# A change to a kernel

A Trainium2 kernel in Tile for eight cores. Each change is traced through the code before it is run; then its result is given, and at the end why.

## The inputs

From the reference program:

~~~python
D_MODEL = 1024
BATCH = 1
SEQ = 128
DEPTH = 2
DEC_BATCH = 1
DEC_SEQ = 512
PAST_LEN = 128
GRID_W = 64
N_HEADS = 16
N_KV_HEADS = 4
HEAD_DIM = D_MODEL // N_HEADS
AXIS_DIM = HEAD_DIM // 2
ROPE_THETA = 10000.0
Q_BLOCK = 128
N_ATTN_LAYERS = (DEPTH + 1) // 2
N_CONV_LAYERS = DEPTH // 2
CONV_W = 3
PEER_HEADS = 8
N_KEYS = 128
N_EXPERTS = N_KEYS * N_KEYS
D_KEY = 256
D_KEY_HALF = D_KEY // 2
PEER_TOPK = 16
TOK_BLOCK = 128
N_MOD = 6
EPS = 1e-6
kernel_name = "hybrid_dit_gqa_shortconv_peer_step"
_drawn_inputs = setup_float32
def setup_float32(seed: int = 0) -> dict:
    key = jax.random.key(0)
    ks = jax.random.split(key, 24)
    f32 = jnp.float32
    D = D_MODEL
    nrm = lambda k, shape, s: jax.random.normal(k, shape, f32) * s
    qkv_cols = (N_HEADS + 2 * N_KV_HEADS) * HEAD_DIM
    return {
        "x_prompt": nrm(ks[0], (BATCH, SEQ, D), 1.0),
        "x_sample": nrm(ks[1], (DEC_BATCH, DEC_SEQ, D), 1.0),
        "cache_k": nrm(ks[2], (DEC_BATCH, N_ATTN_LAYERS, PAST_LEN, N_KV_HEADS, HEAD_DIM), 1.0),
        "cache_v": nrm(ks[3], (DEC_BATCH, N_ATTN_LAYERS, PAST_LEN, N_KV_HEADS, HEAD_DIM), 1.0),
        "c": nrm(ks[4], (DEC_BATCH, D), 1.0),
        "c_ctx": nrm(ks[5], (D,), 1.0),
        "w_ada": nrm(ks[6], (DEPTH, D, N_MOD * D), 0.5 * D ** -0.5),
        "b_ada": nrm(ks[7], (DEPTH, N_MOD * D), 0.02),
        "norm_mix": 1.0 + nrm(ks[8], (DEPTH, D), 0.02),
        "norm_ffn": 1.0 + nrm(ks[9], (DEPTH, D), 0.02),
        "norm_final": 1.0 + nrm(ks[10], (D,), 0.02),
        "w_qkv": nrm(ks[11], (N_ATTN_LAYERS, D, qkv_cols), D ** -0.5),
        "q_gain": 1.0 + nrm(ks[12], (N_ATTN_LAYERS, HEAD_DIM), 0.02),
        "k_gain": 1.0 + nrm(ks[13], (N_ATTN_LAYERS, HEAD_DIM), 0.02),
        "w_o": nrm(ks[14], (N_ATTN_LAYERS, N_HEADS * HEAD_DIM, D), (N_HEADS * HEAD_DIM) ** -0.5),
        "w_bcx": nrm(ks[15], (N_CONV_LAYERS, D, 3 * D), D ** -0.5),
        "conv_w": nrm(ks[16], (N_CONV_LAYERS, CONV_W, D), CONV_W ** -0.5),
        "conv_b": nrm(ks[17], (N_CONV_LAYERS, D), 0.02),
        "w_conv_out": nrm(ks[18], (N_CONV_LAYERS, D, D), D ** -0.5),
        "w_pq": nrm(ks[19], (DEPTH, D, PEER_HEADS * D_KEY), D ** -0.5),
        "sub_keys": nrm(ks[20], (DEPTH, PEER_HEADS, 2, N_KEYS, D_KEY_HALF), D_KEY_HALF ** -0.5),
        "u_exp": nrm(ks[21], (DEPTH, N_EXPERTS, D), D ** -0.5),
        "v_exp": nrm(ks[22], (DEPTH, N_EXPERTS, D), PEER_HEADS ** -0.5),
    }
def setup_float32(seed=0):
    import zlib
    import numpy as np
    out = dict(_drawn_inputs(seed))
    spreads = {}
    factors = {'cache_k': 5.233,
     'cache_v': 4.45,
     'norm_mix': 2.99,
     'norm_ffn': 4.348,
     'norm_final': 8.329,
     'q_gain': 8.0,
     'k_gain': 2.833,
     'conv_b': 27.588}
    for name, (base, spread) in spreads.items():
        noise = np.random.default_rng([zlib.crc32(name.encode()), seed]).standard_normal(out[name].shape)
        drawn = base * np.exp(spread * noise) if base else spread * noise
        out[name] = __import__('jax').numpy.asarray(drawn.astype(out[name].dtype))
    for name, factor in factors.items():
        out[name] = (out[name] * factor).astype(out[name].dtype)
    return out
def setup_inputs():
    return {k: jnp.asarray(v).astype(jnp.bfloat16) for k, v in setup_float32(0).items()}
~~~

## The kernel

This version passes the check below. Parts that the changes do not touch are left out, as marked.

~~~python
from contextlib import ExitStack
import numpy as np
import ml_dtypes
import concourse.bass as bass
import concourse.tile as tile
from concourse import mybir
from concourse.kernels.custom_comms.mesh import (
    tile_mesh_allgather_device,
    tile_mesh_alltoall_device,
    tile_mesh_reducescatter_device,
)
F32 = mybir.dt.float32
BF = mybir.dt.bfloat16
I32 = mybir.dt.int32
U16 = mybir.dt.uint16
ACTF = mybir.ActivationFunctionType
OP = mybir.AluOpType
AX = mybir.AxisListType
GROUPS = [list(range(8))]
CORES = ("core_a", "core_b", "hbm")
EPS = 1e-6
TL, TS, TP = 80, 64, 16
BLOCKS = [(0, 1, 16), (1, 1, 8), (2, 1, 5), (3, 1, 4), (4, 1, 3), (5, 3, 2), (8, 8, 1)]
NC_ = 50
def input_shard_spec():
    return {
        "x_prompt": (None, CORES, None),
        "x_sample": (None, CORES, None),
        "w_ada": (None, None, CORES),
        "b_ada": (None, CORES),
        "u_exp": (None, CORES, None),
        "v_exp": (None, CORES, None),
    }
def const_tables():
    bf = ml_dtypes.bfloat16
    eye = np.eye(128, dtype=np.float32)
# ... lines 37 to 47 left out
    iota = np.tile(np.arange(128, dtype=np.float32), (128, 1))
# ... lines 49 to 65 left out
class K:
    pass
def kernel(tc, ins, outs):
    with ExitStack() as es:
        body(es, tc, ins, outs)
def body(es, tc, ins, outs):
    nc = tc.nc
    mm = nc.tensor.matmul
    cb_np, tab_np, ci_np = const_tables()
    cb_d = nc.inline_tensor(cb_np, name="cbtab")
    tab_d = nc.inline_tensor(tab_np, name="ropetab")
    ci_d = nc.inline_tensor(ci_np, name="citab")
    const = es.enter_context(tc.sbuf_pool(name="const", bufs=1))
    wp = es.enter_context(tc.sbuf_pool(name="wp", bufs=8))
    act2 = es.enter_context(tc.sbuf_pool(name="act2", bufs=2))
    psb = es.enter_context(tc.psum_pool(name="psb", bufs=2))
    pss = es.enter_context(tc.psum_pool(name="pss", bufs=2))
    def big(shape, dt=F32):
        return psb.tile(shape, dt, tag="big", name="big")
    def small(shape, dt=F32, tag=None):
        if tag is not None:
            return pss.tile(shape, dt, tag=tag, name="sm")
        flip[0] ^= 1
        return pss.tile(shape, dt, tag="sm" if flip[0] or fix[0] else "su", name="sm")
    def pu_tile(shape, dt):
        return pss.tile(shape, dt, tag="su", name="su")
    flip, fix = [0], [0]
    nc.scalar.preload_act_table(ACTF.Silu)
    rows = const.tile([96, 128], BF, name="rows")
    rows_c = const.tile([16, 128], BF, name="rows_c")
    nc.sync.dma_start(out=rows_c[0:8, :], in_=ins["c"][:, :].rearrange("a (r p) -> (a r) p", p=128))
    nc.sync.dma_start(out=rows_c[8:16, :], in_=ins["c_ctx"][:].rearrange("(r p) -> r p", p=128))
    cb = const.tile([128, 6, 128], BF, name="cb")
    nc.sync.dma_start(out=cb[:], in_=cb_d[:, :].rearrange("p (a b) -> p a b", a=6))
    eye, onesm, blkm, rotm, iota, iota1 = (cb[:, i, :] for i in range(6))
    wada = {}
    def load_wada(l, after=None):
        wada[l] = []
        for kk in range(2):
            t = wp.tile([128, 4, 768], BF, tag="w", name="wada")
            if after is not None:
                hold(t[0:1, 0, 0:1], after)
            nc.sync.dma_start(
                out=t[:], in_=ins["w_ada"][l, kk * 512:kk * 512 + 512, :].rearrange("(k p) n -> p k n", p=128)
            )
            wada[l].append(t)
    xin = const.tile([80, 1024], BF, tag="skT", name="xin")
    nc.sync.dma_start(out=xin[0:64, :], in_=ins["x_sample"][0, :, :])
    nc.sync.dma_start(out=xin[64:80, :], in_=ins["x_prompt"][0, :, :])
    brow = const.tile([1, 2, 768], BF, name="brow")
    nc.sync.dma_start(out=brow[:], in_=ins["b_ada"][:, :].unsqueeze(0))
    load_wada(0)
    skn, skT = {}, {}
    early = es.enter_context(tc.sbuf_pool(name="early", bufs=1))
    utE = {0: [], 1: []}
    def u_tile(l, i):
        t = wp.tile([128, 1024], BF, tag="un", name="un", bufs=4)
        nc.sync.dma_start(out=t[:], in_=ins["u_exp"][l, i * 128:(i + 1) * 128, :])
        return t
    def u_early(l, n):
        hold_ = None
        for i in range(n):
            if i % 5 == 0:
                hold_ = early.tile([128, 5, 8, 128], BF, tag=("Gs0", "Gr0")[i // 5], name="utE")
            t = u_tile(l, i)
            pu = pu_tile([128, 8, 128], BF)
            for k in range(8):
                nc.tensor.transpose(pu[:, k, :], t[:, k * 128:(k + 1) * 128], eye)
            nc.any.tensor_copy(hold_[:, i % 5, :, :], pu[:])
            utE[l].append(hold_[:, i % 5, :, :])
    def load_sk(l, after=None):
        t = const.tile([128, 16, 128], BF, tag="skn", name="skn")
        if after is not None:
            hold(t[0:1, 0, 0:1], after)
        nc.sync.dma_start(out=t[:], in_=ins["sub_keys"][l, :, :, :, :].rearrange("h c n d -> n (h c) d"))
        skn[l] = t
    def make_skT(l):
        t = const.tile([128, 16, 128], BF, tag="skT", name="skT")
        for b in range(4):
            ps = small([128, 4, 128], BF)
            for j in range(4):
                nc.tensor.transpose(ps[:, j, :], skn[l][:, b * 4 + j, :], eye)
            nc.any.tensor_copy(t[:, b * 4:b * 4 + 4, :], ps[:])
        skT[l] = t
    def hold(t, after):
        nc.gpsimd.tensor_copy(t, after)
    def load_w(src, after=None):
        t = wp.tile([128, 8, 512], BF, tag="w", name="w")
        if after is not None:
            hold(t[0:1, 0, 0:1], after)
        nc.sync.dma_start(out=t[:], in_=src.rearrange("(k p) n -> p k n", p=128))
        return t
    eyef = const.tile([128, 128], F32, name="eyef")
    nc.vector.tensor_copy(eyef[:], eye)
    nc.vector.memset(rows[:], 0.0)
    ones2 = const.tile([1, 4], BF, name="ones2")
    nc.vector.memset(ones2[:, 0:2], 1.0)
    nc.vector.memset(ones2[:, 2:4], 0.0)
    mski = const.tile([80, 2], I32, name="mski")
    nc.vector.memset(mski[:, 0:1], -128)
    nc.vector.memset(mski[:, 1:2], -64)
    pid_s = nc.sync.partition_id()
    tab = const.tile([128, 128], F32, name="tab")
    cosb = lambda n: tab[:, 0:64].unsqueeze(1).to_broadcast([128, n, 64])
    sinb = lambda n: tab[:, 64:128].unsqueeze(1).to_broadcast([128, n, 64])
    cols = const.tile([128, 96], F32, name="cols")
    rps = small([128, 96], BF)
    nc.tensor.transpose(rps[:, 0:16], rows_c[:], eye[0:16, 0:16])
    scf = const.tile([128, 8, 2], F32, name="scf")
    nc.scalar.activation(scf[:], rps[:, 0:16].rearrange("p (c k) -> p k c", c=2), ACTF.Silu)
    tc.keep_in_program_order(nc.scalar.preload_act_table_set("natural_log_exp_and_others"))
    sc = const.tile([128, 8, 4], BF, name="sc")
# ... lines 178 to 181 left out
    def mods_send(l):
        ps = small([128, 6, 4])
        for m in range(6):
            mm(ps[:, m, :], lhsT=brow[0:1, l, m * 128:(m + 1) * 128], rhs=ones2[0:1, :], start=True, stop=False)
            for k in range(8):
                mm(ps[:, m, :], lhsT=wada[l][k // 4][:, k % 4, m * 128:(m + 1) * 128], rhs=sc[:, k, :], start=False, stop=k == 7)
        mlo = act2.tile([128, 6, 2], F32, name="mlo")
        nc.vector.tensor_copy(mlo[:], ps[:, :, 2:4])
        mcol = act2.tile([128, 6, 2], F32, name="mcol")
        nc.vector.tensor_tensor(mcol[:], ps[:, :, 0:2], mlo[:], OP.add)
        pt = small([12, 128])
        nc.tensor.transpose(pt[:], mcol[:].rearrange("p a b -> p (a b)"), eyef[:])
        mrow = act2.tile([12, 128], F32, name="mrow")
        nc.vector.tensor_copy(mrow[:], pt[:])
        mall = act2.tile([12, 8, 128], F32, name="mall", bufs=1)
        tile_mesh_allgather_device(tc, mall[:], mrow[:], "R p f -> S p R f", replica_groups=GROUPS)
        mods[l] = mall[:]
    def mods_take(l):
        mall = mods[l]
        arrived["mods"] = mall[0:1, 0, 0:1]
        pm = small([128, 8, 12])
        for r in range(8):
            nc.tensor.transpose(pm[:, r, :], mall[:, r, :], eyef[0:12, 0:12])
        md = const.tile([128, 6, 8, 2], F32, tag="md%d" % l, name="md")
        nc.vector.tensor_copy(md[:].rearrange("p a b c -> p (a b c)"), pm[:].rearrange("p a b -> p (a b)"))
        mods[l] = md
    x = const.tile([128, 8, 80], F32, name="x")
# ... lines 209 to 212 left out
    epst = const.tile([128, 1], F32, name="epst")
    nc.vector.memset(epst[:], EPS)
    def rsqrt(out, ms):
        nc.scalar.activation(out, ms, ACTF.Ln, bias=epst[:, 0:1])
        nc.scalar.activation(out, out, ACTF.Exp, scale=-0.5)
    HALVES = (slice(0, 4), slice(4, 8))
    def stats(c0=0, c1=80):
        n = c1 - c0
        sq = act2.tile([128, 8, n], BF, tag="sq", name="sq", bufs=1)
        for s in HALVES:
            nc.scalar.activation(sq[:, s, :], x[:, s, c0:c1], ACTF.Square)
        ps = small([128, n])
        for k in range(8):
            mm(ps[:], lhsT=onesm, rhs=sq[:, k, :], start=k == 0, stop=k == 7)
        rstd = act2.tile([128, n], F32, tag="rstd", name="rstd")
        rsqrt(rstd[:], ps[:])
        return rstd
    def norm(A, B, split=False, c0=0, c1=80, rstd=None):
        n = c1 - c0
        xn = act2.tile([128, 8, n], F32, tag="xn", name="xn", bufs=1)
        h = act2.tile([128, 8, n], BF, tag="h", name="h")
        for s in HALVES:
            xs = x[:, s, c0:c1]
            if B is None:
                nc.vector.tensor_tensor(xn[:, s, :], xs, A[:, s].unsqueeze(2).to_broadcast([128, 4, n]), OP.mult)
            else:
                modop(xn[:, s, :], xs, A[:, s, :], OP.mult, c0, c1)
        if rstd is None:
            rstd = stats(c0, c1)
        hl = act2.tile([128, 8, 80], BF, name="hl", bufs=1) if split else None
        for s in HALVES:
            rb = rstd[:].unsqueeze(1).to_broadcast([128, 4, n])
            if B is None:
                nc.vector.tensor_tensor(h[:, s, :], xn[:, s, :], rb, OP.mult)
                continue
            nc.vector.tensor_tensor(xn[:, s, :], xn[:, s, :], rb, OP.mult)
            if split:
                modop(xn[:, s, :], xn[:, s, :], B[:, s, :], OP.add, c0, c1)
                nc.scalar.copy(h[:, s, :], xn[:, s, :])
                nc.vector.tensor_tensor(hl[:, s, :], xn[:, s, :], h[:, s, :], OP.subtract)
            else:
                modop(h[:, s, :], xn[:, s, :], B[:, s, :], OP.add, c0, c1)
        return (h, hl) if split else h
    def segs(c0, c1):
        return [(a, b, c) for a, b, c in ((c0, min(c1, 64), 0), (max(c0, 64), c1, 1)) if a < b]
    def modop(out, in0, m, op, c0=0, c1=80):
        for a, b, c in segs(c0, c1):
            n = m.shape[1]
            i0 = in0[:, :, a - c0:b - c0]
            nc.vector.tensor_tensor(out[:, :, a - c0:b - c0], i0, m[:, :, c:c + 1].to_broadcast([128, n, b - a]), op)
# ... lines 263 to 267 left out
    nc.scalar.dma_start(out=rows[80:88, :], in_=ins["conv_b"][0, :].rearrange("(r p) -> r p", p=128))
    for half in range(2):
        nc.scalar.dma_start(out=rows[88:89, half * 64:half * 64 + 64], in_=ins["q_gain"][:, :])
        nc.scalar.dma_start(out=rows[89:90, half * 64:half * 64 + 64], in_=ins["k_gain"][:, :])
    nc.sync.dma_start(out=tab[:], in_=tab_d[bass.ds(pid_s, 1), :, :].rearrange("a p t -> (a p) t"))
    mods_send(0)
    u_early(0, 7)
    mods_take(0)
    wkv, *wqs = [load_w(ins["w_qkv"][0, :, i * 512:(i + 1) * 512], arrived["mods"]) for i in (2, 0, 1)]
    load_sk(0, arrived["mods"])
    ck = const.tile([128, 256], BF, name="ck")
    cv = const.tile([128, 256], BF, name="cv")
    nc.sync.dma_start(out=ck[:], in_=ins["cache_k"][0, 0, :, :, :].rearrange("t g d -> t (g d)"))
    nc.sync.dma_start(out=cv[:], in_=ins["cache_v"][0, 0, :, :, :].rearrange("t g d -> t (g d)"))
    ci = const.tile([80, 128 + NC_], I32, name="ci")
    nc.sync.dma_start(out=ci[:], in_=ci_d[:, :])
    iota_i, iota50_i = ci[:, 0:128], ci[:, 128:128 + NC_]
    rps2 = small([128, 96], BF)
    nc.tensor.transpose(rps2[:, 0:96], rows[0:96, :], eye[0:96, 0:96])
    nc.vector.tensor_copy(cols[:], rps2[:])
    nmix = [cols[:, 16:24], cols[:, 24:32]]
# ... lines 289 to 294 left out
    def make_ab(l, mix):
        md = mods[l]
        o = 0 if mix else 3
        nw = (nmix if mix else nffn)[l]
        a = const.tile([128, 8, 2], F32, tag="a%d%d" % (l, mix), name="a_s")
        nc.vector.scalar_tensor_tensor(
            out=a[:], in0=md[:, o + 1, :, :], scalar=1.0, in1=nw.unsqueeze(2).to_broadcast([128, 8, 2]), op0=OP.add, op1=OP.mult
        )
        return a[:], md[:, o, :, :], md[:, o + 2, :, :]
    def proj(w, lcols, rhs, ps, rhs2=None):
        for j, get in enumerate(lcols):
            for k in range(8):
                last = mm(ps[:, j, :], lhsT=get(w, k), rhs=rhs[:, k, :], start=k == 0, stop=k == 7 and rhs2 is None)
                if rhs2 is not None:
                    mm(ps[:, j, :], lhsT=get(w, k), rhs=rhs2[:, k, :], start=False, stop=k == 7)
        return last
    std4 = [lambda w, k, j=j: w[:, k, j * 128:(j + 1) * 128] for j in range(4)]
    def residual(p, G, k0, n, c0=0, c1=80):
        tmp = act2.tile([128, n, c1 - c0], F32, tag="rtmp", name="rtmp")
        modop(tmp, p, G[:, k0:k0 + n, :], OP.mult, c0, c1)
        xv = x[:, k0:k0 + n, c0:c1]
        nc.vector.tensor_tensor(xv, xv, tmp[:], OP.add)
    Am, Bm, Gm = make_ab(0, True)
    h, hl = norm(Am, Bm, split=True, rstd=rstd0)
    with ExitStack() as a_es:
        ap = a_es.enter_context(tc.sbuf_pool(name="attn", bufs=1))
        ap2 = a_es.enter_context(tc.sbuf_pool(name="attn2", bufs=2))
        pk = small([128, 2, 80])
        proj(wkv, std4[0:2], h, pk, hl)
        pvv = small([128, 2, 80])
        proj(wkv, std4[2:4], h, pvv)
        def headnorm(src, gain, dst):
            n = dst.shape[1]
            sq = ap2.tile([128, n, 80], BF, tag="hsq%d" % n, name="hsq")
            nc.scalar.activation(sq[:], src, ACTF.Square)
            ps = small([128, n, 80])
            mm(ps[:], lhsT=blkm, rhs=sq[:], start=True, stop=True)
            r = ap2.tile([128, n, 80], F32, tag="hr%d" % n, name="hr")
            rsqrt(r[:], ps[:])
            nc.vector.scalar_tensor_tensor(out=dst, in0=src, scalar=gain, in1=r[:], op0=OP.mult, op1=OP.mult)
        def split(src, hi, lo):
            nc.scalar.copy(hi, src)
            nc.vector.tensor_tensor(lo, src, hi, OP.subtract)
        def rope(qn, n):
            nh = ap2.tile([128, n, 64], BF, tag="nh%d" % n, name="nh")
            nl = ap2.tile([128, n, 64], BF, tag="nl%d" % n, name="nl")
            split(qn[:, :, 0:64], nh[:], nl[:])
            ps = small([128, n, 64])
            mm(ps[:], lhsT=rotm, rhs=nh[:], start=True, stop=False)
            mm(ps[:], lhsT=rotm, rhs=nl[:], start=False, stop=True)
            t1 = ap2.tile([128, n, 64], F32, tag="t1%d" % n, name="t1")
            t2 = ap2.tile([128, n, 64], F32, tag="t2%d" % n, name="t2")
            nc.vector.tensor_tensor(t2[:], qn[:, :, 0:64], cosb(n), OP.mult)
            nc.vector.tensor_tensor(t1[:], ps[:], sinb(n), OP.mult)
            nc.vector.tensor_tensor(qn[:, :, 0:64], t1[:], t2[:], OP.add)
        kv = ap.tile([128, 6, 80], BF, name="kv")
        nc.scalar.copy(kv[:, 4:6, :], pvv[:])
        kn = ap2.tile([128, 2, 80], F32, name="kn")
        headnorm(pk[:], kg, kn[:])
        rope(kn[:], 2)
        split(kn[:], kv[:, 0:2, :], kv[:, 2:4, :])
        KV = ap.tile([128, 8, 6, 80], BF, name="KV")
        tile_mesh_allgather_device(tc, KV[:], kv[:], "R p a t -> S p R a t", replica_groups=GROUPS)
        got = KV[0:1, 0, 0, 0:1]
        keep = arrived["kv1"] = const.tile([1, 1], BF, name="keep")[:]
        nc.gpsimd.tensor_copy(keep, got)
        wo = []
        for b in range(2):
            t = wp.tile([128, 8, 512], BF, tag="w", name="wo")
            hold(t[0:1, 0, 0:1], got)
            hold(t[64:65, 0, 0:1], KV[64:65, 0, 0, 0:1])
            src = ins["w_o"][0, :, b * 512:(b + 1) * 512].rearrange("(m a r c) n -> a c m r n", m=2, a=2, r=4)
            for a in range(2):
                for m in range(2):
                    nc.sync.dma_start(out=t[a * 64:a * 64 + 64, m * 4:m * 4 + 4, :], in_=src[a, :, m, :, :])
            wo.append(t)
        load_wada(1, got)
        qS = ap.tile([128, 2, 8, 64], BF, name="qS")
        qP = ap.tile([128, 2, 8, 16], BF, name="qP")
        for p in range(2):
            pq = small([128, 4, 80])
            wqp = ap.tile([128, 8, 512], BF, name="wqp", bufs=2)
# ... lines 377 to 382 left out
            qn = ap2.tile([128, 4, 80], F32, name="qn")
            headnorm(pq[:], qg, qn[:])
            rope(qn[:], 4)
            ts = slice(p * 4, p * 4 + 4)
            split(qn[:, :, 0:64], qS[:, 0, ts, :], qS[:, 1, ts, :])
            split(qn[:, :, 64:80], qP[:, 0, ts, :], qP[:, 1, ts, :])
        ckT = ap.tile([128, 2, 2, 128], BF, name="ckT")
        nc.gpsimd.memset(ckT[:], 0.0)
        kP = ap.tile([128, 2, 4, 8, 16], BF, name="kP")
        nc.gpsimd.memset(kP[:], 0.0)
        A2 = [slice(0, 64), slice(64, 128)]
        pc = small([128, 2, 128], BF)
        for i in range(2):
            nc.tensor.transpose(pc[:, i, :], ck[:, i * 128:i * 128 + 128], eye)
        for a, sl in enumerate(A2):
            nc.vector.tensor_copy(ckT[sl, a, :, :], pc[sl, :, :])
        make_skT(0)
        for a, sl in enumerate(A2):
            nc.vector.tensor_copy(kP[sl, a, :, :, :], KV[sl, :, 0:4, 64:80].rearrange("p r a t -> p a r t"))
        vP = ap.tile([128, 2, 8, 16], BF, name="vP")
        nc.vector.tensor_copy(vP[:], KV[:, :, 4:6, 64:80].rearrange("p r a t -> p a r t"))
        vS = ap.tile([128, 2, 8, 64], BF, name="vS")
        nc.scalar.copy(vS[:], KV[:, :, 4:6, 0:64].rearrange("p r a t -> p a r t"))
        V = ap.tile([128, 4, 2, 128], BF, name="V")
        Vp = ap.tile([128, 2, 128], BF, name="Vp")
        kf = ap.tile([128, 2, 128], BF, name="kf")
        oT = ap.tile([128, 8, 80], BF, name="oT")
        flat = lambda v: v.rearrange("p a b -> p (a b)")
        def values():
            for kt in range(4):
                pv = small([128, 2, 128], BF)
                for i in range(2):
                    nc.tensor.transpose(pv[:, i, :], flat(vS[:, i, 2 * kt:2 * kt + 2, :]), eye)
                nc.scalar.copy(V[:, kt, :, :], pv[:])
            pv = small([128, 2, 128], BF)
            for i in range(2):
                nc.tensor.transpose(pv[:, i, :], flat(vP[:, i, :, :]), eye)
            nc.scalar.copy(Vp[:], pv[:])
            pv = small([128, 2, 128])
            for m in range(2):
                for c in range(4):
                    mm(pv[:, m, :], lhsT=flat(kP[:, c // 2, 2 * (c % 2) + m, :, :]), rhs=eye, start=c == 0, stop=c == 3)
            nc.vector.tensor_copy(kf[:], pv[:])
            nc.sync.dma_start(out=outs[3][0, 0, :, :, :].rearrange("t g d -> t (g d)"), in_=flat(Vp[:]))
            nc.sync.dma_start(out=outs[2][0, 0, :, :, :].rearrange("t g d -> t (g d)"), in_=flat(kf[:]))
        def sums(mx, n):
            if n == 2:
                nc.vector.tensor_tensor(mx[:, 4:6], mx[:, 4:6], mx[:, 6:8], OP.add)
            nc.vector.reciprocal(mx[:, 4:6], mx[:, 4:6])
        class Sample:
            def __init__(self, m, rp):
                self.m, self.rp, self.t0 = m, rp, m * 4 + rp * 2
            def scores(self):
                m, t0 = self.m, self.t0
                self.S, self.C = big([128, 2, 512]), small([128, 2, 128], F32, "su")
                for a, sl in enumerate(A2):
                    S = self.S[:, a, :]
                    lq = [flat(qS[sl, c, t0:t0 + 2, :]) for c in range(2)]
                    mm(S, lhsT=lq[0], rhs=KV[sl, :, m, 0:64], start=True, stop=False)
                    mm(S, lhsT=lq[0], rhs=KV[sl, :, 2 + m, 0:64], start=False, stop=False)
                    mm(S, lhsT=lq[1], rhs=KV[sl, :, m, 0:64], start=False, stop=True)
                for a in range(2):
                    for c in range(2):
                        mm(self.C[:, a, :], lhsT=flat(qS[:, c, t0:t0 + 2, :]), rhs=ckT[:, a, m, :], start=c == 0, stop=c == 1)
            def soft_a(self):
                self.P = ap2.tile([128, 2, 640], BF, name="P")
                mx = self.mx = ap2.tile([128, 8], F32, name="mx")
                nc.vector.reduce_max(mx[:, 2:4], self.C[:], AX.X, negate=True)
                nc.vector.reduce_max(mx[:, 0:2], self.S[:], AX.X, negate=True)
                nc.vector.tensor_tensor(mx[:, 0:2], mx[:, 0:2], mx[:, 2:4], OP.min)
                for a in range(2):
                    P = self.P[:, a, :]
                    nc.scalar.activation(P[:, 0:512], self.S[:, a, :], ACTF.Exp, bias=mx[:, a:a + 1], accum_out=mx[:, 4 + a:5 + a])
                    nc.scalar.activation(P[:, 512:640], self.C[:, a, :], ACTF.Exp, bias=mx[:, a:a + 1], accum_out=mx[:, 6 + a:7 + a])
            def turn(self):
                sums(self.mx, 2)
                self.pT = []
                for a in range(2):
                    P = self.P[:, a, :]
                    nc.vector.tensor_scalar(P, P, self.mx[:, 4 + a:5 + a], None, OP.mult)
                    pT = small([128, 5, 128], BF, "sm")
                    for kt in range(5):
                        nc.tensor.transpose(pT[:, kt, :], P[:, kt * 128:(kt + 1) * 128], eye)
                    self.pT.append(pT)
            def turned(self):
                self.PT = ap2.tile([128, 2, 5, 128], BF, name="PT")
                for a in range(2):
                    nc.scalar.copy(self.PT[:, a, :, :], self.pT[a][:])
            def values(self):
                m = self.m
                po = small([128, 128], F32, "su")
                for a, sl in enumerate(A2):
                    for kt in range(5):
                        lv = V[:, kt, m, sl] if kt < 4 else cv[:, m * 128 + a * 64:m * 128 + a * 64 + 64]
                        mm(po[sl, :], lhsT=lv, rhs=self.PT[:, a, kt, :], start=kt == 0, stop=kt == 4)
                nc.vector.tensor_copy(oT[:, self.t0:self.t0 + 2, 0:64], po[:].rearrange("q (a b) -> q a b", a=2))
        class Prompt:
            def __init__(self, m):
                self.m = m
            def scores(self):
                m = self.m
                self.S = small([64, 2, 128], F32, "su")
                for a, sl in enumerate(A2):
                    for i, (cq, ckk) in enumerate(((0, 0), (0, 2), (1, 0))):
                        mm(
                            self.S[:, a, :], lhsT=flat(qP[:, cq, m * 4:m * 4 + 4, :]), rhs=flat(kP[:, a, ckk + m, :, :]),
                            start=i == 0, stop=i == 2,
                        )
            def soft_a(self):
                self.P = ap2.tile([64, 2, 128], BF, name="Pp")
                mx = self.mx = ap2.tile([64, 6], F32, name="mxp")
                nc.vector.reduce_max(mx[:, 0:2], self.S[:], AX.X, negate=True)
                for a in range(2):
                    nc.scalar.activation(self.P[:, a, :], self.S[:, a, :], ACTF.Exp, bias=mx[:, a:a + 1], accum_out=mx[:, 4 + a:5 + a])
            def turn(self):
                sums(self.mx, 1)
                self.pT = small([128, 2, 64], BF, "sm")
                for a in range(2):
                    P = self.P[:, a, :]
                    nc.vector.tensor_scalar(P, P, self.mx[:, 4 + a:5 + a], None, OP.mult)
                    nc.tensor.transpose(self.pT[:, a, :], P, eye[0:64, 0:64])
            def turned(self):
                self.PT = ap2.tile([128, 2, 64], BF, name="PTp")
                nc.scalar.copy(self.PT[:], self.pT[:])
            def values(self):
                po = small([128, 64], F32, "su")
                for a, sl in enumerate(A2):
                    mm(po[sl, :], lhsT=Vp[:, self.m, sl], rhs=self.PT[:, a, :], start=True, stop=True)
                nc.vector.tensor_copy(oT[:, self.m * 4:self.m * 4 + 4, 64:80], po[:].rearrange("q (a b) -> q a b", a=4))
        items = [Sample(0, 0), Sample(0, 1), Prompt(0), Sample(1, 0), Prompt(1), Sample(1, 1)]
        ET = mybir.EngineType
        with tc.manual_schedule(engines={ET.PE, ET.DVE, ET.Activation}):
            items[0].scores()
            items[1].scores()
            items[0].soft_a()
            values()
            for i, it in enumerate(items):
                if i + 1 < len(items):
                    items[i + 1].soft_a()
                if i + 2 < len(items):
                    items[i + 2].scores()
                it.turn()
                it.turned()
                if i > 0:
                    items[i - 1].values()
            items[-1].values()
        for b in range(2):
            pr = small([128, 4, 80])
            proj(wo[b], std4, oT, pr)
            residual(pr, Gm, b * 4, 4)
    def peer(l, Af, Bf, Gf, got, after_v=None):
        wpq = [load_w(ins["w_pq"][l, :, i * 512:(i + 1) * 512], got) for i in range(4)]
        Vt = []
        n_early = len(utE[l])
        un = [u_tile(l, i) if i >= n_early else None for i in range(16)]
        fix[0] = 1
        h = norm(Af, Bf)
        H = work.tile([128, 8, 8, 80], BF, tag="H", name="H")
        tile_mesh_allgather_device(tc, H[:], h[:], "R p k t -> S p R k t", replica_groups=GROUPS)
        ga = work.tile([128, 16, 2, 8, 40], BF, tag="ga", name="ga")
        Grs = []
        with tc.sbuf_pool(name="route%d" % l, bufs=1) as rp, tc.sbuf_pool(name="route2%d" % l, bufs=2) as rp2:
            qT = rp.tile([128, 16, 80], BF, name="qT")
            for b in range(4):
                pq = small([128, 4, 80])
                arrived["pq"] = proj(wpq[b], std4, h, pq).ins
                nc.scalar.copy(qT[:, b * 4:b * 4 + 4, :], pq[:])
            sE = work.tile([80, 16, 128], F32, tag="Gs1", name="sE")
            for b in range(4):
                ps = small([80, 4, 128])
                for j in range(4):
                    mmi = mm(ps[:, j, :], lhsT=qT[:, b * 4 + j, :], rhs=skT[l][:, b * 4 + j, :], start=True, stop=True)
                nc.vector.scalar_tensor_tensor(
                    out=sE[:, b * 4:b * 4 + 4, :].bitcast(I32), in0=ps[:].bitcast(I32), scalar=mski[:, 0:1],
                    in1=iota_i.unsqueeze(1).to_broadcast([80, 4, 128]), op0=OP.bitwise_and, op1=OP.bitwise_or,
                )
# ... lines 559 to 561 left out
            v = rp.tile([80, 16, 16], F32, name="v")
            for m in range(16):
                tmp = rp2.tile([80, 128], F32, name="mrt")
# ... lines 565 to 567 left out
            idx = rp.tile([80, 8, 2, 16], I32, name="idx")
# ... lines 569 to 571 left out
            idf = rp.tile([80, 8, 2, 16], F32, name="idf")
            nc.gpsimd.tensor_copy(idf[:], idx[:])
            nc.gpsimd.tensor_scalar(idf[:, :, 0, :], idf[:, :, 0, :], 128.0, 128.0, OP.mult, OP.add)
            v4 = v[:].rearrange("p (h c) k -> p h c k", c=2)
            cand = rp.tile([80, 8, NC_], F32, name="cand")
            ce = rp.tile([80, 8, NC_], F32, name="ce")
            for dst, src, eng in ((cand, v4, nc.vector), (ce, idf[:], nc.gpsimd)):
                off = 0
                for a0, na, nb in BLOCKS:
# ... lines 581 to 597 left out
            w16 = rp.tile([80, 8, 16], F32, name="w16")
            for hh in range(8):
                tmp = rp2.tile([80, NC_], F32, name="mrt2")
# ... lines 601 to 604 left out
            pe = rp.tile(sh3, F32, name="pe")
            nc.vector.tensor_tensor(pe[:], cand[:], w16[:, :, 0:1].to_broadcast(sh3), OP.subtract)
            nc.scalar.activation(pe[:], pe[:], ACTF.Exp)
            msk = rp.tile(sh3, F32, name="msk")
            nc.vector.tensor_tensor(msk[:], cand[:], w16[:, :, 15:16].to_broadcast(sh3), OP.is_ge)
            nc.vector.tensor_tensor(pe[:], pe[:], msk[:], OP.mult)
            Z = rp.tile([80, 8, 2], F32, name="Z")
            nc.vector.tensor_reduce(Z[:, :, 0:1], pe[:], AX.X, OP.add)
            nc.vector.reciprocal(Z[:, :, 1:2], Z[:, :, 0:1])
            key = rp.tile(sh3, I32, name="key")
# ... lines 615 to 619 left out
            kw = rp.tile([80, 128], F32, name="kw")
            for hh in range(8):
                tmp = rp2.tile([80, NC_], F32, name="mrt2")
# ... lines 623 to 627 left out
            iu = rp.tile([80, 2, 128], U16, name="iu")
            nc.vector.tensor_scalar(iu[:, 0, :], hi, 7, None, OP.logical_shift_right)
            nc.vector.tensor_scalar(iu[:, 1, :], hi, 127, None, OP.bitwise_and)
            sl3 = rp.tile([80, 3, 128], BF, name="sl3")
# ... lines 632 to 636 left out
            slT = rp.tile([128, 3, 80], BF, name="slT")
            nc.vector.tensor_copy(slT[:], pst[:])
            for hf in range(2):
                Gs = (early, work)[hf].tile([128, 8, 16, 40], BF, tag="Gs%d" % hf, name="Gs")
                gsv = Gs[:].rearrange("p s i t -> p (s i) t")
                for t8 in range(5):
                    t0 = hf * 40 + t8 * 8
                    sh = [128, 8, 128]
                    A8 = rp2.tile(sh, BF, name="A8")
                    B8 = rp2.tile(sh, BF, name="B8")
# ... lines 647 to 655 left out
                Gr = (early, work)[hf].tile([128, 8, 16, 40], BF, tag=("Gr0", "H")[hf], name="Gr")
                Grs.append(Gr)
                tile_mesh_alltoall_device(tc, Gr[:], Gs[:], "R p S i t -> S p R i t", replica_groups=GROUPS)
        for i in range(16):
            if i < n_early:
                ut = utE[l][i]
            else:
# ... lines 663 to 665 left out
                ut = wp.tile([128, 8, 128], BF, tag="ut", name="ut", bufs=3)[:]
                nc.any.tensor_copy(ut, pu[:])
            pa = big([128, 2, 512])
            for k in range(8):
                for hf in range(2):
                    mm(pa[:, hf, 0:320], lhsT=ut[:, k, :], rhs=H[:, :, k, hf * 40:hf * 40 + 40], start=k == 0, stop=k == 7)
            nc.scalar.activation(
                ga[:, i, :, :, :].rearrange("p h r t -> p h (r t)"), pa[:, :, 0:320], ACTF.Gelu_apprx_tanh
            )
            if i in (1, 3, 5, 7):
                c = i // 2
                vt = wp.tile([128, 16, 256], BF, tag="w", name="vt")
                nc.scalar.copy(vt[0:1, 0, 0:1], ga[0:1, i, 0, 0, 0:1])
                Vt.append(vt)
                nc.sync.dma_start(
                    out=vt[:], in_=ins["v_exp"][l, :, c * 256:(c + 1) * 256].rearrange("(e p) d -> p e d", p=128)
                )
# ... lines 683 to 687 left out
        for hf in range(2):
# ... lines 689 to 691 left out
            Pb = (early, work)[hf].tile([128, 8, 8, 40], BF, tag="Gs%d" % hf, name="Pb")
            for dtc in range(8):
                po = big([128, 320])
                for i in range(16):
                    mmi = mm(
                        po[:], lhsT=Vt[dtc // 2][:, i, (dtc % 2) * 128:(dtc % 2) * 128 + 128],
                        rhs=ga[:, i, hf, :, :].rearrange("p r t -> p (r t)"), start=i == 0, stop=i == 15,
                    )
                if hf == 0 and dtc == 0:
                    arrived["stage2"] = mmi.ins
                nc.any.tensor_copy(Pb[:, :, dtc, :], po[:].rearrange("p (s t) -> p s t", s=8))
            Mr = act2.tile([128, 8, 40], BF, name="Mr")
            tile_mesh_reducescatter_device(tc, Mr[:], Pb[:], "R p S d t -> S p d t", replica_groups=GROUPS)
# ... lines 705 to 710 left out
    def load_conv(step, after):
        for i in ((2, 4, 3, 5)[step:step + 1] if step < 4 else (0, 1)):
            t = wp.tile([128, 8, 512], BF, tag="w", name="w")
            if after is not None:
                nc.scalar.copy(t[0:1, 0, 0:1], after)
            nc.sync.dma_start(out=t[:], in_=ins["w_bcx"][0, :, i * 512:(i + 1) * 512].rearrange("(k p) n -> p k n", p=128))
            wbcx.append(t)
        if step == 4:
            wco.append(load_w(ins["w_conv_out"][0, :, 0:512]))
            load_sk(1)
    peer(0, Af, Bf, Gf, arrived["kv1"], load_conv)
    wco.append(load_w(ins["w_conv_out"][0, :, 512:1024], arrived["mr"]))
    with tc.issue_after(arrived["stage2"]):
        mods_take(1)
    make_skT(1)
    Am, Bm, Gm = make_ab(1, True)
    h = norm(Am, Bm)
    pid_v = nc.vector.partition_id()
    with ExitStack() as c_es:
        cp = c_es.enter_context(tc.sbuf_pool(name="conv", bufs=1))
        u = cp.tile([128, 8, 84], F32, name="u")
        ed = cp.tile([128, 8, 4], BF, name="ed")
        E = cp.tile([128, 10, 8, 4], BF, name="E")
        nc.vector.memset(E[:], 0.0)
        nc.vector.memset(u[:], 0.0)
        cacc = cp.tile([128, 8, 82], F32, name="cacc")
        ct = cp.tile([128, 8, 82], F32, name="ct")
        for b in range(2):
# ... lines 739 to 742 left out
            gc = cp.tile([128, 4, 80], F32, tag="gc%d" % b, name="gc")
            nc.scalar.copy(gc[:], pg[:])
            bs = slice(b * 4, b * 4 + 4)
            nc.vector.tensor_tensor(u[:, bs, 1:65], gc[:, :, 0:64], px[:, :, 0:64], OP.mult)
# ... lines 747 to 759 left out
        keep = arrived["edge"] = const.tile([1, 1], BF, name="keep1")[:]
        nc.gpsimd.tensor_copy(keep, E[0:1, 1, 0, 0:1])
        left = E[:, bass.ds(pid_v, 1), :, :]
        right = E[:, bass.ds(pid_v + 2, 1), :, :]
        et = cp.tile([128, 8, 4], F32, name="et")
# ... lines 765 to 767 left out
        z = cp.tile([128, 8, 80], BF, name="z")
# ... lines 769 to 772 left out
            nc.vector.tensor_tensor(z[:, bs, 0:64], cacc[:, bs, 0:64], pb[:, :, 0:64], OP.mult)
            nc.vector.tensor_tensor(z[:, bs, 64:80], cacc[:, bs, 66:82], pb[:, :, 64:80], OP.mult)
        for b in range(2):
            pr = small([128, 4, 80])
            proj(wco[b], std4, z, pr)
            residual(pr, Gm, b * 4, 4)
    u_early(1, 10)
    Af, Bf, Gf = make_ab(1, False)
    def finish(hf):
        c0 = hf * 40
        y = norm(nfin, None, c0=c0, c1=c0 + 40)
        py = small([40, 8, 128], BF)
        for k in range(8):
            nc.tensor.transpose(py[:, k, :], y[:, k, :], eye)
        yt = early.tile([40, 1024], BF, tag="Gr0", name="yt")
        nc.vector.tensor_copy(yt[:], py[:].rearrange("p a b -> p (a b)"))
        Y = work.tile([40, 8, 1024], BF, tag=("H", "ga")[hf], name="Y")
        tile_mesh_allgather_device(tc, Y[:], yt[:], "R p f -> S p R f", replica_groups=GROUPS)
        ys = outs[1][0, :, :].rearrange("(r t) d -> t r d", r=8)
        if hf == 0:
            nc.sync.dma_start(out=ys[0:40, :, :], in_=Y[:])
        else:
            nc.sync.dma_start(out=ys[40:64, :, :], in_=Y[0:24, :, :])
            nc.scalar.dma_start(out=outs[0][0, :, :].rearrange("(r t) d -> t r d", r=8), in_=Y[24:40, :, :])
    peer(1, Af, Bf, Gf, arrived["edge"])
    finish(0)
    finish(1)
~~~

## The check

Each version is built for the chip and then run in the instruction-level simulator with its race detector on. The run must end, and the outputs must be finite and agree with the reference within bounds. A version can fail by a data race, a semaphore race, a deadlock, NaN or inf, wrong values, a read of memory that it has not written, or a refusal by the build. The simulator fills memory that was never written with NaN and refuses most reads of bytes that still belong to an earlier tile. Tile gives a tile its slot at its first write; tiles of one tag take their slots in the order in which the code first writes them, while other ready work may be reordered; a deadlock over slots is found when the kernel is built. The race detector takes semaphore waits and drains, with what follows from them, as order. Queue order serves between TensorE's matmuls and transposes, except in the row-tile case below; on another engine it does not order a compute instruction's write after an earlier compute instruction's read, whatever the distance. It also counts as data races, when nothing orders them, two engines on one PSUM bank and 32-partition quadrant, reads included; two matmuls from different row tiles of one tiling mode into one bank and quadrant; and two Pool instructions in which different Q7 cores both read or both write the same 16 partitions, the cores being counted from each operand's start partition. A wait on an engine's compute instruction covers its earlier compute instructions. Most reads of SBUF or PSUM bytes last written under another tensor's name are refused, padding included.

## Change 1, to the kernel above

~~~diff
--- before.py
+++ after.py
@@ -122,12 +122,12 @@
         t = wp.tile([128, 1024], BF, tag="un", name="un", bufs=4)
         nc.sync.dma_start(out=t[:], in_=ins["u_exp"][l, i * 128:(i + 1) * 128, :])
         return t
-    def u_early(l, n):
+    def u_early(l, n, tiles=None):
         hold_ = None
         for i in range(n):
             if i % 5 == 0:
                 hold_ = early.tile([128, 5, 8, 128], BF, tag=("Gs0", "Gr0")[i // 5], name="utE")
-            t = u_tile(l, i)
+            t = tiles[i] if tiles else u_tile(l, i)
             pu = pu_tile([128, 8, 128], BF)
             for k in range(8):
                 nc.tensor.transpose(pu[:, k, :], t[:, k * 128:(k + 1) * 128], eye)
@@ -139,14 +139,13 @@
             hold(t[0:1, 0, 0:1], after)
         nc.sync.dma_start(out=t[:], in_=ins["sub_keys"][l, :, :, :, :].rearrange("h c n d -> n (h c) d"))
         skn[l] = t
-    def make_skT(l):
-        t = const.tile([128, 16, 128], BF, tag="skT", name="skT")
-        for b in range(4):
-            ps = small([128, 4, 128], BF)
-            for j in range(4):
-                nc.tensor.transpose(ps[:, j, :], skn[l][:, b * 4 + j, :], eye)
-            nc.any.tensor_copy(t[:, b * 4:b * 4 + 4, :], ps[:])
-        skT[l] = t
+    def make_skT(l, b, copy):
+        if b == 0:
+            skT[l] = const.tile([128, 16, 128], BF, tag="skT", name="skT")
+        ps = small([128, 4, 128], BF)
+        for j in range(4):
+            nc.tensor.transpose(ps[:, j, :], skn[l][:, b * 4 + j, :], eye)
+        copy(skT[l][:, b * 4:b * 4 + 4, :], ps[:])
     def hold(t, after):
         nc.gpsimd.tensor_copy(t, after)
     def load_w(src, after=None):
@@ -271,7 +270,7 @@
         nc.scalar.dma_start(out=rows[89:90, half * 64:half * 64 + 64], in_=ins["k_gain"][:, :])
     nc.sync.dma_start(out=tab[:], in_=tab_d[bass.ds(pid_s, 1), :, :].rearrange("a p t -> (a p) t"))
     mods_send(0)
-    u_early(0, 7)
+    tiles0 = [u_tile(0, i) for i in range(4)]
     mods_take(0)
     wkv, *wqs = [load_w(ins["w_qkv"][0, :, i * 512:(i + 1) * 512], arrived["mods"]) for i in (2, 0, 1)]
     load_sk(0, arrived["mods"])
@@ -316,6 +315,7 @@
         nc.vector.tensor_tensor(xv, xv, tmp[:], OP.add)
     Am, Bm, Gm = make_ab(0, True)
     h, hl = norm(Am, Bm, split=True, rstd=rstd0)
+    u_early(0, 4, tiles0)
     with ExitStack() as a_es:
         ap = a_es.enter_context(tc.sbuf_pool(name="attn", bufs=1))
         ap2 = a_es.enter_context(tc.sbuf_pool(name="attn2", bufs=2))
@@ -396,13 +396,12 @@
             nc.tensor.transpose(pc[:, i, :], ck[:, i * 128:i * 128 + 128], eye)
         for a, sl in enumerate(A2):
             nc.vector.tensor_copy(ckT[sl, a, :, :], pc[sl, :, :])
-        make_skT(0)
         for a, sl in enumerate(A2):
             nc.vector.tensor_copy(kP[sl, a, :, :, :], KV[sl, :, 0:4, 64:80].rearrange("p r a t -> p a r t"))
         vP = ap.tile([128, 2, 8, 16], BF, name="vP")
         nc.vector.tensor_copy(vP[:], KV[:, :, 4:6, 64:80].rearrange("p r a t -> p a r t"))
         vS = ap.tile([128, 2, 8, 64], BF, name="vS")
-        nc.scalar.copy(vS[:], KV[:, :, 4:6, 0:64].rearrange("p r a t -> p a r t"))
+        nc.vector.tensor_copy(vS[:], KV[:, :, 4:6, 0:64].rearrange("p r a t -> p a r t"))
         V = ap.tile([128, 4, 2, 128], BF, name="V")
         Vp = ap.tile([128, 2, 128], BF, name="Vp")
         kf = ap.tile([128, 2, 128], BF, name="kf")
@@ -418,13 +417,6 @@
             for i in range(2):
                 nc.tensor.transpose(pv[:, i, :], flat(vP[:, i, :, :]), eye)
             nc.scalar.copy(Vp[:], pv[:])
-            pv = small([128, 2, 128])
-            for m in range(2):
-                for c in range(4):
-                    mm(pv[:, m, :], lhsT=flat(kP[:, c // 2, 2 * (c % 2) + m, :, :]), rhs=eye, start=c == 0, stop=c == 3)
-            nc.vector.tensor_copy(kf[:], pv[:])
-            nc.sync.dma_start(out=outs[3][0, 0, :, :, :].rearrange("t g d -> t (g d)"), in_=flat(Vp[:]))
-            nc.sync.dma_start(out=outs[2][0, 0, :, :, :].rearrange("t g d -> t (g d)"), in_=flat(kf[:]))
         def sums(mx, n):
             if n == 2:
                 nc.vector.tensor_tensor(mx[:, 4:6], mx[:, 4:6], mx[:, 6:8], OP.add)
@@ -435,23 +427,24 @@
             def scores(self):
                 m, t0 = self.m, self.t0
                 self.S, self.C = big([128, 2, 512]), small([128, 2, 128], F32, "su")
+                for a in range(2):
+                    for c in range(2):
+                        mm(self.C[:, a, :], lhsT=flat(qS[:, c, t0:t0 + 2, :]), rhs=ckT[:, a, m, :], start=c == 0, stop=c == 1)
                 for a, sl in enumerate(A2):
                     S = self.S[:, a, :]
                     lq = [flat(qS[sl, c, t0:t0 + 2, :]) for c in range(2)]
+                    mm(S, lhsT=eye, rhs=KV[:, :, m, 0:64], start=True, stop=True)
                     mm(S, lhsT=lq[0], rhs=KV[sl, :, m, 0:64], start=True, stop=False)
                     mm(S, lhsT=lq[0], rhs=KV[sl, :, 2 + m, 0:64], start=False, stop=False)
                     mm(S, lhsT=lq[1], rhs=KV[sl, :, m, 0:64], start=False, stop=True)
-                for a in range(2):
-                    for c in range(2):
-                        mm(self.C[:, a, :], lhsT=flat(qS[:, c, t0:t0 + 2, :]), rhs=ckT[:, a, m, :], start=c == 0, stop=c == 1)
             def soft_a(self):
                 self.P = ap2.tile([128, 2, 640], BF, name="P")
                 mx = self.mx = ap2.tile([128, 8], F32, name="mx")
                 nc.vector.reduce_max(mx[:, 2:4], self.C[:], AX.X, negate=True)
-                nc.vector.reduce_max(mx[:, 0:2], self.S[:], AX.X, negate=True)
-                nc.vector.tensor_tensor(mx[:, 0:2], mx[:, 0:2], mx[:, 2:4], OP.min)
                 for a in range(2):
                     P = self.P[:, a, :]
+                    nc.vector.reduce_max(mx[:, a:a + 1], self.S[:, a, :], AX.X, negate=True)
+                    nc.vector.tensor_tensor(mx[:, a:a + 1], mx[:, a:a + 1], mx[:, 2 + a:3 + a], OP.min)
                     nc.scalar.activation(P[:, 0:512], self.S[:, a, :], ACTF.Exp, bias=mx[:, a:a + 1], accum_out=mx[:, 4 + a:5 + a])
                     nc.scalar.activation(P[:, 512:640], self.C[:, a, :], ACTF.Exp, bias=mx[:, a:a + 1], accum_out=mx[:, 6 + a:7 + a])
             def turn(self):
@@ -515,16 +508,19 @@
             items[0].scores()
             items[1].scores()
             items[0].soft_a()
-            values()
             for i, it in enumerate(items):
                 if i + 1 < len(items):
                     items[i + 1].soft_a()
+                if i == 0:
+                    values()
                 if i + 2 < len(items):
                     items[i + 2].scores()
                 it.turn()
                 it.turned()
                 if i > 0:
                     items[i - 1].values()
+                if 1 <= i <= 4:
+                    make_skT(0, i - 1, nc.vector.tensor_copy)
             items[-1].values()
         for b in range(2):
             pr = small([128, 4, 80])
@@ -722,7 +718,8 @@
     wco.append(load_w(ins["w_conv_out"][0, :, 512:1024], arrived["mr"]))
     with tc.issue_after(arrived["stage2"]):
         mods_take(1)
-    make_skT(1)
+    for b in range(4):
+        make_skT(1, b, nc.any.tensor_copy)
     Am, Bm, Gm = make_ab(1, True)
     h = norm(Am, Bm)
     pid_v = nc.vector.partition_id()
@@ -776,6 +773,13 @@
             pr = small([128, 4, 80])
             proj(wco[b], std4, z, pr)
             residual(pr, Gm, b * 4, 4)
+        pv = small([128, 2, 128])
+        for m in range(2):
+            for c in range(4):
+                mm(pv[:, m, :], lhsT=flat(kP[:, c // 2, 2 * (c % 2) + m, :, :]), rhs=eye, start=c == 0, stop=c == 3)
+        nc.vector.tensor_copy(kf[:], pv[:])
+        nc.gpsimd.dma_start(out=outs[3][0, 0, :, :, :].rearrange("t g d -> t (g d)"), in_=flat(Vp[:]))
+        nc.gpsimd.dma_start(out=outs[2][0, 0, :, :, :].rearrange("t g d -> t (g d)"), in_=flat(kf[:]))
     u_early(1, 10)
     Af, Bf, Gf = make_ab(1, False)
     def finish(hf):
~~~

### Trace

**1. The diff, hunk by hunk.**
- `u_early(l, n, tiles=None)` can take ready `un` tiles; it touches tags `un`, `su`, `Gs0`, `Gr0`.
- `make_skT(l, b, copy)` does one of four groups per call: const tag `skT`, one PSUM tile from `small`.
- `u_early(0, 7)` becomes four early loads, `tiles0`, and later `u_early(0, 4, tiles0)`.
- The `vS` copy goes from ScalarE to VectorE.
- `values()` loses the `kf` product and the two cache output DMAs.
- `Sample.scores` puts C first and adds `mm(S, lhsT=eye, ...)`.
- `soft_a` takes the maximum per half `a`.
- The item loop calls `values()` after `items[1].soft_a()`, and `make_skT(0, i - 1, ...)` at i = 1..4.
- `make_skT(1)` becomes a loop of four.
- The `kf` product, its copy and both DMAs now stand at the end of the conv block, on the Pool queue for the DMAs.

**2. The early expert tiles.** Does tag `un` run out? It has `bufs=4` and `tiles0` holds exactly four, written by DMA before anything reads them. In `u_early`, i = 0..3 all give `i // 5 == 0`, so one `Gs0` tile is made, `utE[0]` has four entries, and `Gr0` is not used. In `peer(0)`, `n_early = 4`, the list has None for 0..3 and `u_tile` for 4..15; the fifth `un` tile waits for the transposes of the first, which are earlier in the code. For i = 3 the loop takes `utE[l][3]`, for i = 4 the loaded tile. The count is consistent.

**3. The extra matmul.** Does it spoil S? For a = 0 it writes 512 columns, 8 x 64, of bank 0 of the `big` tile with `start=True`. The next matmul on the same columns has `start=True` again; the Trainium skill's PSUM page says that such a matmul clears the bits of the bank and overwrites. The eye result is gone before any read. For a = 1 the same happens in the second bank. The first uses all 128 rows and the followers 64: these are different tiling modes, so the stated race between row tiles of one mode is not met. KV is written on all partitions by the allgather. The values stay right.

**4. C first, and the per-half maximum.** C is one bank, and `reduce_max(mx[:, 2:4], self.C[:])` reads it before either Exp. At a = 0 VectorE reads S bank 0, folds `mx[:, 0:1]` with `mx[:, 2:3]`, and ScalarE then reads bank 0 and C. At a = 1 VectorE reads bank 1, which ScalarE may not touch until `mx[:, 1:2]` is written. The accumulators land in columns 4..7, apart from 0..3. Tile supplies the waits. `2 + a:3 + a` gives columns 2 and 3, as needed.

**5. Slots inside the manual schedule.** Can program order on three engines stall over `sm` and `su`, two slots each? Start: C0 and C1 take both `su` slots. Both are read by `items[0].soft_a` and `items[1].soft_a`, which now precede `values()`, so its five alternating tiles find slots. i = 0: Prompt S2 takes `su`, then two `pT` take `sm` and `turned` frees them. i = 1: soft_a 2 frees S2, C3 takes `su`, values 0 takes the other, its copy frees it, and `make_skT` group 0 gets a free slot under either tag. i = 2: soft_a 3 frees C3, S4 takes one, `pT` one `sm`, values 1 and group 1 follow. i = 4: soft_a 5 frees C5, no new scores, values 3, group 3. i = 5: values 4, then values 5 after the loop. Every release is earlier in program order, so nothing circles here.

**6. The keys.** Are all four groups of `skT[0]` written? i - 1 runs 0,1,2,3, covering rows 0..15. The first call creates the tile in the slot of `xin`, whose readers are the early transposes. `skn[0]` comes from `load_sk(0, ...)`, before. For l = 1 the loop gives the same four groups. VectorE reads PSUM and writes SBUF, which is legal. The `vS` copy is SBUF to SBUF on VectorE, also legal.

**7. The moved cache output: who owns its tiles?** The moved lines read `kP` and `Vp` and write `kf`:
`mm(pv[:, m, :], lhsT=flat(kP[...]), rhs=eye, ...)`, `nc.vector.tensor_copy(kf[:], pv[:])`, `in_=flat(Vp[:])`.
All three come from `ap.tile(...)`, and `ap = a_es.enter_context(tc.sbuf_pool(name="attn", bufs=1))`. The block `with ExitStack() as a_es` ends after the `wo` projections, before `peer(0, ...)`. The names still exist in Python, but the pool is closed. No hunk moves them to `const`.

**8. What follows from late use.** A tile's release depends on all of its accessors. The release of `kP` thus comes after the matmuls in the conv block, that of `kf` and `Vp` after the two Pool DMAs. Pools opened after `a_es` closes can be given the space of the closed pool and must then await its releases. The line that opens `work` is left out; `route0` is printed inside `peer`, so it opens later for certain.

Can the late matmuls run ahead of `peer(0)`? `pv = small([128, 2, 128])` has tag `su`, as has one `pr` of the conv block: `peer` ends with `fix[0] = 0`, so `small` alternates its tags again. Tiles of a tag are first written in code order, so this `pv` follows that `pr`, whose matmuls need the result of `peer(0)` and with it all four `pq` tiles. With two `sm` slots, the third `pq` needs the first freed by `nc.scalar.copy(qT[...], pq[:])`. That copy is the first write of `qT`, in `route0`. If `qT` lies over the attention space it waits for `kP`, `kf` and `Vp`, the first two of these wait for `pv`, and `pv` waits for `pq`. The circle closes. Exact addresses are not shown, but later `peer` and conv tiles, all before `pv`, feed the `pr` that `pv` follows.

**9. Alternatives.** Were space reused without that wait, `kP` would hold another tile's bytes at the late read, and the simulator would refuse it. A builder might also reject use of a closed pool's tile outright. Release by all accessors favours the cycle.

**10. Weighing.** Steps 2 to 6 close. Step 7 is a lifetime fault on every schedule. The forecast is that the build finds a slot deadlock, with a refused stale read or a build check as the lesser possibilities.

Verdict before the run: it deadlocks (chance of passing: 5 in 100).

### Result

The version deadlocked.

~~~text
concourse.bass_interp.DeadlockException: Deadlock detected!
Tile ut_1928 (needed by I-1929, BassInstAnyTensorCopy from kernel.py::663) is waiting for a slot of tag 'ut' (without tag= or offset=, a tile's tag is its name) of pool 'wp' (bufs=3); all of that tag's slots are held by ut_1838, ut_1867, ut_1899.
Tile su_1980 (needed by I-1981, InstMatmult from kernel.py::661) is waiting for a slot of tag 'su' (without tag= or offset=, a tile's tag is its name) of pool 'pss' (bufs=2); all of that tag's slots are held by su_1919, su_1951.
Tile un_1107 (needed by I-1108, InstDMACopy from kernel.py::123) is waiting for a slot of tag 'un' (without tag= or offset=, a tile's tag is its name) of pool 'wp' (bufs=4); all of that tag's slots are held by un_1099, un_1101, un_1103, un_1105.
Tile sm_1304 (needed by I-1305, InstMatmult from kernel.py::550) is waiting for a slot of tag 'sm' (without tag= or offset=, a tile's tag is its name) of pool 'pss' (bufs=2); all of that tag's slots are held by sm_1292, sm_1298.
If the tiles on a line above must be live at the same time, raise bufs= for their tag or give some of them another tag.
Core 0, ins I-1071, BassTilePoolBoundary (release boundary of pool attn) from kernel.py::319 deadlocked waiting for instruction I-2936, InstMatmult from kernel.py::779 to complete in instruction I-1071
Core 0, ins I-1071, BassTilePoolBoundary (release boundary of pool attn) from kernel.py::319 deadlocked waiting for instruction I-2937, InstMatmult from kernel.py::779 to complete in instruction I-1071
Core 0, ins I-1071, BassTilePoolBoundary (release boundary of pool attn) from kernel.py::319 deadlocked waiting for instruction I-2942, InstTensorCopy from kernel.py::780 to complete in instruction I-1071
Core 0, ins I-1071, BassTilePoolBoundary (release boundary of pool attn) from kernel.py::319 deadlocked waiting for instruction I-2944, InstDMACopy from kernel.py::782 to complete in instruction I-1071
[cut]
~~~

## Trying a fix

Steps 7 and 8 found it: boundary I-1071 of pool `attn` awaits late matmuls I-2936 and I-2937, copy I-2942 and DMA I-2944, while `sm_1304` lacks a slot. The message is cut. The readers must precede the pool's close; moving them there needs no longer-lived space.

~~~diff
--- before.py
+++ after.py
@@ -527,4 +527,11 @@
             proj(wo[b], std4, oT, pr)
             residual(pr, Gm, b * 4, 4)
+        pv = small([128, 2, 128])
+        for m in range(2):
+            for c in range(4):
+                mm(pv[:, m, :], lhsT=flat(kP[:, c // 2, 2 * (c % 2) + m, :, :]), rhs=eye, start=c == 0, stop=c == 3)
+        nc.vector.tensor_copy(kf[:], pv[:])
+        nc.gpsimd.dma_start(out=outs[3][0, 0, :, :, :].rearrange("t g d -> t (g d)"), in_=flat(Vp[:]))
+        nc.gpsimd.dma_start(out=outs[2][0, 0, :, :, :].rearrange("t g d -> t (g d)"), in_=flat(kf[:]))
     def peer(l, Af, Bf, Gf, got, after_v=None):
         wpq = [load_w(ins["w_pq"][l, :, i * 512:(i + 1) * 512], got) for i in range(4)]
@@ -774,11 +781,4 @@
             proj(wco[b], std4, z, pr)
             residual(pr, Gm, b * 4, 4)
-        pv = small([128, 2, 128])
-        for m in range(2):
-            for c in range(4):
-                mm(pv[:, m, :], lhsT=flat(kP[:, c // 2, 2 * (c % 2) + m, :, :]), rhs=eye, start=c == 0, stop=c == 3)
-        nc.vector.tensor_copy(kf[:], pv[:])
-        nc.gpsimd.dma_start(out=outs[3][0, 0, :, :, :].rearrange("t g d -> t (g d)"), in_=flat(Vp[:]))
-        nc.gpsimd.dma_start(out=outs[2][0, 0, :, :, :].rearrange("t g d -> t (g d)"), in_=flat(kf[:]))
     u_early(1, 10)
     Af, Bf, Gf = make_ab(1, False)
~~~

The cache product and both Pool DMAs now follow the `wo` projections inside `a_es`, still outside the manual schedule, so the boundary of `attn` waits only for earlier work. The one added PSUM tile alternates with the two `pr` tiles, whose readers precede it. No SBUF is added. The remaining risk is a fault that the deadlock hid, above all the `eye` matmul before the 64-row matmuls in one bank; it looks smaller than the gain. Chance of passing: 83 in 100.

The patched version passed the check.

The patched version passed, but was not run on a chip. The run confirms that with the late accesses inside `a_es` the build completes; it does not show which space closed the circle. The patch cures the fault. It gives up the deferral of the product and both DMAs into the conv block, but keeps them out of `values()` and on the Pool queue. Holding `kP`, `kf` and `Vp` in `const` is another place to mend, if its space suffices. "Steps 7 and 8 found it" holds for the lifetime and for `pv` waiting behind `peer(0)`, not for step 8's link through `qT`.

## Why change 1 failed

The message gives the rule: a pool's release boundary waits for every access to its tiles, however late in the code. Tiles of one tag are first written in code order, so a late access that needs a PSUM slot can itself wait for work that needs the closed pool's space. Before the change the product and both DMAs stood in `values()`, inside `a_es`, so every access preceded the boundary.

On a chip. The build stops while the instructions are being ordered, so no program exists and nothing reaches a chip.

The trace in hindsight. Step 7 decided it, and step 8 has the wrong link. It closes the circle at the third `pq` and the copy into `qT`. The waiting matmul of the message stands at line 550, which by the printed line marks is `mmi = mm(ps[:, j, :], lhsT=qT[...], ...)`, after all four `pq` tiles, so those copies did not hold the `sm` slots. The score tiles are freed by the `scalar_tensor_tensor` that writes `sE`, a tile of `work`. That `sE` needed the space of the closed pool is likely, but the line that opens `work` is left out. Recounted: four `un` tiles for `bufs=4`, groups 0 to 3 of `skT`, two `sm` slots and four `pq` tiles all hold. The result settles step 9's doubt: the late use was neither a stale read nor a refusal, but a wait. The patched version keeps the `eye` matmul, the per-half maximum and the `make_skT` calls, so steps 3 to 6 stand in the check.

To carry over. When a change moves an instruction past the end of a `with` block, check which pool owns each of its operands, and whether the instruction waits, through a slot or through its data, for work that needs that pool's space.
